# Transformer layer with mixed attention, cross-attention and a 32-expert feed-forward

A Trainium2 kernel in Tile, and a series of changes to it. Each change is traced through the code, then its result is given.

The kernel computes one layer for 256 tokens of 1024 features: delta-rule and differential attention merged by gates, cross-attention, a mixture of 32 experts, and layer norms. The expert phase is a Python loop over 16 pairs: matmuls with one-hot tiles gather up to `CAP` = 64 tokens per expert, the tensor engine runs both projections into PSUM banks, the scalar engine copies results to `Y`, and `add_out` adds the weighted rows to `acc`. Weights arrive by DMAs on the sync queue into tiles from `slot`, which walks the ten entries of `RINGS`; each expert takes four `w1` and two `w2` tiles. Tokens beyond 64 are handled in runtime `tc.If` blocks, by `overflow_in` and `overflow_out` for experts from `ND` on and by `overflow_again`, with weights loaded again on the gpsimd queue, for the first four. The framework derives the semaphores from tile accesses, and a slot changes hands only when every access of its old tile is done.

## The inputs

The reference program's inputs, by name, type and shape:

~~~text
x: float32 [1, 256, 1024]
mem: float32 [1, 256, 1024]
positions: int32 [1, 256]
w_in: float32 [1, 1024, 9232]
diff_lambda_q1: float32 [1, 64]
diff_lambda_k1: float32 [1, 64]
diff_lambda_q2: float32 [1, 64]
diff_lambda_k2: float32 [1, 64]
diff_subln_g: float32 [1, 128]
w_diff_o: float32 [1, 1024, 1024]
gdn_conv_w: float32 [1, 4, 3072]
gdn_A_log: float32 [1, 8]
gdn_dt_bias: float32 [1, 8]
gdn_norm_g: float32 [1, 128]
w_gdn_o: float32 [1, 1024, 1024]
w_mix_o: float32 [1, 1024, 1024]
ln1_g: float32 [1, 1024]
ln1_b: float32 [1, 1024]
w_cq: float32 [1, 1024, 1024]
w_ck: float32 [1, 1024, 1024]
w_cv: float32 [1, 1024, 1024]
w_co: float32 [1, 1024, 1024]
ln2_g: float32 [1, 1024]
ln2_b: float32 [1, 1024]
w_router: float32 [1, 1024, 32]
b_router: float32 [1, 32]
w_exp_in: float32 [1, 32, 1024, 2048]
b_exp_in: float32 [1, 32, 2048]
w_exp_out: float32 [1, 32, 1024, 1024]
b_exp_out: float32 [1, 32, 1024]
ln3_g: float32 [1, 1024]
ln3_b: float32 [1, 1024]
~~~

## The kernel

This version passes the check below. Parts that the changes do not touch are left out, as marked.

~~~python
import math
from contextlib import ExitStack
import numpy as np
import concourse.bacc as bacc
import concourse.bass as bass
import concourse.tile as tile
from concourse import mybir
from concourse.bass_utils import run_bass_kernel_spmd
from concourse.masks import make_identity
from concourse._compat import with_exitstack
F32 = mybir.dt.float32
F32R = mybir.dt.float32r
BF16 = mybir.dt.bfloat16
I32 = mybir.dt.int32
U32 = mybir.dt.uint32
AF = mybir.ActivationFunctionType
OP = mybir.AluOpType
AX = mybir.AxisListType
P = 128
D = 1024
T = 256
NT = T // P
KT = D // P
E = 32
CAP = 64
HD = 8
NB = (2, 3, 3)
NRING = (3, 3, 3)
NG = 2
ND = 4
DP = 8
ALPHA = 2.0 ** 0.25
LAMBDA_INIT = 0.8 - 0.6 * math.exp(0.0)
NEG = -1.0e30
BIG = 3.0e38
ROPE_THETA = 500000.0
ROT = 16
DQ, DK, DV, GQ, GK, GV, GZ, GB, GA, GTA, GTB = (
    0, 1024, 2048, 3072, 4096, 5120, 6144, 7168, 7176, 7184, 8208)
@with_exitstack
def layer_kernel(ctx, tc, a, out, dbg=None):
    nc = tc.nc
    dbg = dbg or {}
    def probe(name, src):
        if name in dbg:
            nc.sync.dma_start(dbg[name], src)
    PSUM = bass.MemoryType.PSUM
    left, right = ExitStack(), ExitStack()
    def pool(stack, name, bufs=1, side="left"):
        return stack.enter_context(tc.tile_pool(name=name, bufs=bufs, side=side, reuse_waits="tile"))
    stP = ExitStack()
    pg = stP.enter_context(tc.tile_pool(name="pg", bufs=NB[0], space=PSUM))
    pj = stP.enter_context(tc.tile_pool(name="pj", bufs=NB[1], space=PSUM))
    pp = stP.enter_context(tc.tile_pool(name="pp", bufs=NB[2], space=PSUM))
    keep = pool(ctx, "keep")
    ring = pool(ctx, "ring", bufs=NRING[0])
    def gbank(name):
        return pg.tile([P, 512], F32, tag="pg", name=name)
    def jbank(name):
        return pj.tile([P, 512], F32, tag="pj", name=name)
    def bank(name):
        return pp.tile([P, 512], F32, tag="pp", name=name)
    def v4(ps):
        return ps.rearrange("p (u c) -> p u c", u=4)
    def v2(ps, n=2):
        return ps.rearrange("p (u c) -> p u c", u=2)
# ... lines 67 to 75 left out
    def wchunk(view, name, parts=1):
        w = ring.tile([P, 8, 512], F32, tag="ring", name=name)
        n = 512 // parts
        for c in range(0, 512, n):
            nc.sync.dma_start(w[:, :, c:c + n], view[:, :, c:c + n])
        return w
    def sq(name, half):
        return a[name][0].rearrange("(k p) n -> p k n", p=P)[:, :, half * 512:half * 512 + 512]
    def split_load(dst, src, name):
        h, l = dst
        raw = ring.tile([P, KT, T], F32, tag="ring", name=name + "raw")
        for q in range(2):
            ks = slice(4 * q, 4 * q + 4)
            nc.sync.dma_start(raw[:, ks], src[:, ks])
            if q == 0 and name == "xT":
                nc.sync.dma_start(feat, a["feat"])
        for q in range(2):
            ks = slice(4 * q, 4 * q + 4)
# ... lines 94 to 96 left out
    def hl_tile(p, tag, name):
        t = p.tile([P, 2, 8, T], F32R, tag=tag, name=name)
        return t[:, 0], t[:, 1]
    feat = wk.tile([P, 8 * 16 + 96 + 2], F32, name="feat")
# ... lines 101 to 103 left out
    rows = tp.tile([P, 16 + 256], F32, tag="u", name="rows")
    alog, dtb = rows[:, 0:8], rows[:, 8:16]
    lamv = rows[:, 16:272].rearrange("p (i d) -> p i d", i=4)
    posi = wk.tile([P, NT], I32, name="posi")
    xT = hl_tile(A0, "xT", "xT")
    xraw = split_load(xT, a["xT"], "xT")
    ws0 = [wchunk(w_in[0], "w_g00", 2)]
    nc.sync.dma_start(rows, a["rows"].to_broadcast([P, 16 + 256]))
    nc.sync.dma_start(posi, a["positions"].rearrange("o (t p) -> p (o t)", p=P))
    upper = wk.tile([P, P], F32, name="upper")
    nc.sync.dma_start(upper, a["masks"][:, 0:P])
    msk = mk.tile([P, 3 * P + 7 * 32], F32, name="msk")
    nc.sync.dma_start(msk, a["masks"][:, P:])
    ident = keep.tile([P, P], F32, name="ident")
    make_identity(nc, ident)
    iota_s = keep.tile([P, T], F32, name="iota_s")
    nc.gpsimd.iota(iota_s, pattern=[[1, T]], base=0, channel_multiplier=0,
                   allow_small_or_imprecise_dtypes=True)
    Gt = keep.tile([P, NT, E], F32, name="Gt")
    posm = keep.tile([P, NT, E], F32, name="posm")
    cnt_i = keep.tile([1, E], I32, name="cnt_i")
    ones = wk.tile([P, P], F32, name="ones")
    nc.gpsimd.memset(ones, 1.0)
    def rsqrt(p, v, n, tag, steps=3):
        h = p.tile([P, n], I32, tag=tag + "h", name=tag + "h")
        nc.vector.tensor_scalar(h, v.bitcast(I32), 1, None, op0=OP.arith_shift_right)
        s = p.tile([P, n], I32, tag=tag + "s", name=tag + "s")
        nc.vector.tensor_scalar(s, h, -1.0, float(0x5F3759DF), op0=OP.mult, op1=OP.add)
        y = s.bitcast(F32)
        t = p.tile([P, n], F32, tag=tag + "t", name=tag + "t")
        r = p.tile([P, n], F32, tag=tag + "r", name=tag + "r")
# ... lines 135 to 143 left out
    abT = tp.tile([16, T], F32, tag="th", name="abT")
# ... lines 145 to 148 left out
    ab = wk.tile([P, NT, 16], F32, name="ab")
    nc.vector.tensor_copy(ab, ps_ab2[:, 0:32].rearrange("p (t n) -> p t n", t=NT))
    nc.vector.tensor_scalar(convw, convw, 0.5, None, op0=OP.mult)
    def split(raw, shape, name):
        h = hl.tile(shape, F32R, tag="wh", name=name + "h")
        l = hl.tile(shape, F32R, tag="wl", name=name + "l")
        nc.scalar.activation(h, raw, AF.Copy)
        nc.vector.tensor_tensor(l, raw, h, op=OP.subtract)
        return h, l
    def proj_fm(ps, src, w, cb, name):
        h, l = split(w[:, :, cb * P:(cb + 1) * P], [P, KT, P], f"{name}{cb}")
        for k in range(KT):
            nc.tensor.matmul(ps, h[:, k, :], src[0][:, k, :], start=k == 0, stop=False)
            nc.tensor.matmul(ps, h[:, k, :], src[1][:, k, :], start=False, stop=False)
            nc.tensor.matmul(ps, l[:, k, :], src[0][:, k, :], start=False, stop=k == KT - 1)
    def proj_tm(src, w, c0, n, name, alloc=jbank):
# ... lines 165 to 176 left out
        return pss
    def fm_chunk(src, view, name, half, done):
        w = wchunk(view, f"w_{name}{half}")
        def part(pr):
            ps = jbank(f"ps_{name}{half}{pr}")
            for j in range(2):
                proj_fm(ps[:, j * T:(j + 1) * T], src, w, pr * 2 + j, f"w{name}{half}")
            j0 = half * 4 + pr * 2
            done(slice(j0, j0 + 2), v2(ps))
        return [lambda: part(0), lambda: part(1)]
    def fm_pairs(src, view, name, done):
        for half in range(2):
            for part in fm_chunk(src, view(half), name, half, done):
                part()
    def gate_chunk(c):
        i, half = c // 2, c % 2
        return fm_chunk(xT, w_in[14 + c], f"gt{i}", half, lambda js, ps: nc.scalar.activation(
            gates[i][:, js, :], ps, AF.Tanh, scale=0.5))
    goT = hl_tile(A0, "goT", "goT")
    gates = [A0.tile([P, 8, T], F32, tag=f"gate{i}", name=f"gate{i}") for i in range(2)]
# ... lines 197 to 199 left out
    def split_evac(dst, hs, ts, ps, scale, name):
        h, l = dst[0][:, hs, ts], dst[1][:, hs, ts]
        nc.scalar.activation(h, ps, AF.Copy, scale=scale)
        nc.vector.scalar_tensor_tensor(l, ps, scale, h, op0=OP.mult, op1=OP.subtract)
    B32 = [slice(32 * b, 32 * b + 32) for b in range(4)]
    def cmask(i):
        return msk[:, None, 3 * P + 32 * i:3 * P + 32 * i + 32].to_broadcast([P, 4, 32])
    def c4(ps):
        return ps[:, 0:128].rearrange("p (u c) -> p u c", u=4)
    def turn(dst, src):
        nc.vector.transpose(dst.rearrange("p u c -> p (u c)"), src.rearrange("p u c -> p (u c)"))
    def diag(ps, l, r):
        for u in range(4):
            for b in range(4):
                nc.tensor.matmul(ps[B32[b], u * 32:u * 32 + 32], l[B32[b], u, :], r[B32[b], u, :],
                                 start=True, stop=True, tile_position=(32 * b, 32 * b))
    units = [(hl_, c) for hl_ in range(2) for c in range(2)]
    marks = []
    def gdn_proj(g, extra=()):
        res = []
        ws = [ws0.pop() if ws0 else wchunk(w_in[2 * g], f"w_g{g}0"), wchunk(w_in[2 * g + 1], f"w_g{g}1")]
        for i in range(3):
            dst = gp.tile([P, 2, T], F32, tag="qkv"[i] + "T", bufs=2, name=f"{'qkv'[i]}T{g}")
            u = tp.tile([P, 2, T], F32, tag="u", name=f"u{g}{i}")
            for hh in range(2):
# ... lines 225 to 229 left out
                for tau in (2, 1, 0):
                    sh = 3 - tau
                    m1 = nc.vector.scalar_tensor_tensor(y[:, sh:], ps[:, :T - sh], convw[:, blk, tau:tau + 1],
                                                   y[:, sh:], op0=OP.mult, op1=OP.add)
                if not marks:
                    marks.extend((m0, m1))
            th = tp.tile([P, 2, T], F32, tag="th", name=f"th{g}{i}")
# ... lines 237 to 241 left out
        zs = gp.tile([P, NT, 2 * P], F32, tag="zs", bufs=2, name=f"zs{g}")
# ... lines 243 to 248 left out
    def gdn_chain(g, QT, KTt, VT, zs):
        H = [2 * g, 2 * g + 1]
        Hs = slice(2 * g, 2 * g + 2)
        ps_n = gbank(f"ps_n{g}")
        for i, src in enumerate((QT, KTt)):
            s2 = tp.tile([P, 2, T], F32, tag="th", name=f"s2_{i}{g}")
# ... lines 255 to 260 left out
        ss = gp.tile([P, 2, NT, 2], F32, tag="ss", name=f"ss{g}")
# ... lines 262 to 265 left out
        bk = gp.tile([P, NT, 2], F32, tag="bk", name=f"bk{g}")
        nc.vector.tensor_tensor(bk, beta[:, :, Hs], rk, op=OP.mult)
        bk2 = gp.tile([P, NT, 2], F32, tag="bk2", name=f"bk2{g}")
        nc.vector.tensor_tensor(bk2, bk, rk, op=OP.mult)
        nbkg = gp.tile([P, 2], F32, tag="nbkg", name=f"nbkg{g}")
        nc.vector.scalar_tensor_tensor(nbkg, bk2[:, 1, :], -1.0, eG[:, 1, Hs], op0=OP.mult, op1=OP.mult)
        psT = gbank(f"psT{g}")
        for u, (hh, c) in enumerate(units):
            gcol = gdec[:, c, H[hh]:H[hh] + 1]
            sl = psT[:, u * P:(u + 1) * P]
            nc.tensor.matmul(sl, gcol.to_broadcast([P, P]), upper, start=True, stop=False)
            nc.tensor.matmul(sl, identb, m_decT, start=False, stop=True)
        qkT = gp.tile([P, 4, P], F32, tag="qkT", name=f"qkT{g}")
        for u, (hh, c) in enumerate(units):
            nc.scalar.activation(qkT[:, u, :], psT[:, u * P:(u + 1) * P], AF.Exp,
                                 bias=Gn[:, c, H[hh]:H[hh] + 1])
        psD = gbank(f"psD{g}")
        for u, (hh, c) in enumerate(units):
            gcol = gdec[:, c, H[hh]:H[hh] + 1]
            sl = psD[:, u * P:(u + 1) * P]
            nc.tensor.matmul(sl, gcol.to_broadcast([P, P]), upper, start=True, stop=False)
            nc.tensor.matmul(sl, identb, m_dec, start=False, stop=True)
        L = gp.tile([P, 4, P], F32, tag="L", name=f"L{g}")
        for u, (hh, c) in enumerate(units):
            nc.scalar.activation(L[:, u, :], psD[:, u * P:(u + 1) * P], AF.Exp,
                                 bias=Gc[:, c, H[hh]:H[hh] + 1], scale=-1.0)
        ps_kk = gbank(f"ps_kk{g}")
        for u, (hh, c) in enumerate(units):
            kx = KTt[:, hh, c * P:(c + 1) * P]
            nc.tensor.matmul(ps_kk[:, u * P:(u + 1) * P], kx, kx, start=True, stop=True)
        for u, (hh, c) in enumerate(units):
            nc.vector.scalar_tensor_tensor(L[:, u, :], ps_kk[:, u * P:(u + 1) * P],
                                           bk2[:, c, hh:hh + 1], L[:, u, :], op0=OP.mult, op1=OP.mult)
        Lc, Rc, Tc = (gp.tile([P, 4, 32], F32, tag=n, name=f"{n}{g}") for n in ("Lc", "Rc", "Tc"))
        for b in range(4):
            if b % 2:
                nc.vector.tensor_copy(Lc[B32[b]], L[B32[b], :, B32[b]])
            else:
                nc.scalar.activation(Lc[B32[b]], L[B32[b], :, B32[b]], AF.Copy)
        turn(Rc, Lc)
# ... lines 306 to 309 left out
        R = gp.tile([P, 4, P], F32, tag="R", name=f"R{g}")
# ... lines 311 to 314 left out
        kx = gp.tile([P, 4, P], F32, tag="kx", name=f"kx{g}")
# ... lines 316 to 321 left out
        vb = gp.tile([P, 4, P], F32, tag="vb", name=f"vb{g}")
# ... lines 323 to 330 left out
        for n in range(4):
            p1 = gbank(f"p1_{g}_{n}")
            diag(p1, Lc, Rc)
            W = gp.tile([P, 4, 32], F32, tag="W", name=f"W{g}_{n}")
# ... lines 335 to 346 left out
        W = gp.tile([P, 4, 32], F32, tag="W", name=f"W{g}_4")
# ... lines 348 to 361 left out
        T6 = gp.tile([P, 4, 64], F32, tag="T6", name=f"T6{g}")[0:64]
# ... lines 363 to 365 left out
        W6 = gp.tile([P, 4, 64], F32, tag="W6", name=f"W6{g}")[0:64]
# ... lines 367 to 371 left out
        go = gp.tile([P, NT, 2, P], F32, tag="go", name=f"go{g}")
# ... lines 373 to 378 left out
        vw = gp.tile([P, 4, P], F32, tag="vw", name=f"vw{g}")
# ... lines 380 to 386 left out
        S = gp.tile([P, 2, P], F32, tag="T6", name=f"S{g}")
# ... lines 388 to 397 left out
        v1 = gp.tile([P, 2, P], F32, tag="W6", name=f"v1{g}")
# ... lines 399 to 407 left out
        gss = gp.tile([P, NT, 2], F32, tag="gss", name=f"gss{g}")
        for c in range(NT):
            for hh in range(2):
                j = tp.tile([P, P], F32, tag="same", bufs=1, name=f"gj{g}{c}{hh}")
                nc.scalar.activation(j, go[:, c, hh, :], AF.Square, accum_out=gss[:, c, hh:hh + 1])
        rq2 = gp.tile([P, NT, 2], F32, tag="rq2", name=f"rq2{g}")
# ... lines 414 to 417 left out
        gsc = gp.tile([P, NT, 2], F32, tag="gsc", name=f"gsc{g}")
# ... lines 419 to 428 left out
    def diff_v(g2):
        w = wchunk(w_in[12 + g2], f"w_dv{g2}")
        dv = dp.tile([P, NT, 512], F32, tag="dv", bufs=1, name=f"dv{g2}")
        pss = proj_tm(xT, w, 0, 512, f"dv{g2}")
        for t in range(NT):
            nc.scalar.activation(dv[:, t], pss[t], AF.Copy)
        return dv
    def diff_qk(g):
        w = wchunk(w_in[8 + g], f"w_d{g}")
        dT = dp.tile([P, 4, T], F32, tag="dT", bufs=1, name=f"dT{g}")
        pss = proj_tm(xT, w, 0, 512, f"d{g}")
        for t in range(NT):
            nm = f"d{g}{t}"
            tok = dp.tile([P, 512], F32, tag="tok", name="tok" + nm)
# ... lines 443 to 447 left out
            r4 = dp.tile([P, 4, 8, 8], F32, tag="r4", bufs=1, name="r4" + nm)
# ... lines 449 to 461 left out
    def diff_attn(g, dT, dv):
        do = dp.tile([P, NT, 2, P], F32, tag="do", bufs=1, name=f"do{g}")
        dss = dp.tile([P, NT, 2], F32, tag="dss", bufs=1, name=f"dss{g}")
        for hh in range(2):
            h = 2 * g + hh
            ex = dp.tile([P, 2, 2, T], F32, tag="ex", name=f"ex{h}")
            mx = dp.tile([P, 2, 2], F32, tag="mx", name=f"mx{h}")
            se = dp.tile([P, 2, 2], F32, tag="se", name=f"se{h}")
# ... lines 470 to 494 left out
            pT = dp.tile([P, 3, P], F32, tag="pT", name=f"pT{h}")
# ... lines 496 to 501 left out
            for t in range(NT):
                j = tp.tile([P, P], F32, tag="same", bufs=1, name=f"dj{h}{t}")
# ... lines 504 to 514 left out
    with tc.issue_after(marks[1].ins), tc.issue_after(marks[0].ins):
        beta = wk.tile([P, NT, HD], F32, name="beta")
        gdec = wk.tile([P, NT, HD], F32, name="gdec")
# ... lines 518 to 520 left out
        spx = wk.tile([P, NT, HD], F32, name="spx")
        spa = wk.tile([P, NT, HD], F32, name="spa")
        spu = wk.tile([P, NT, HD], F32, name="spu")
# ... lines 524 to 541 left out
        Gc = wk.tile([P, NT, HD], F32, name="Gc")
        Gn = wk.tile([P, NT, HD], F32, name="Gn")
        eG = wk.tile([P, NT, HD], F32, name="eG")
        eGl = wk.tile([P, NT, HD], F32, name="eGl")
# ... lines 546 to 551 left out
        identb = wk.tile([P, P], BF16, name="identb")
        nc.scalar.activation(identb, ident, AF.Copy)
        addm = wk.tile([P, 3, P], BF16, name="addm")
# ... lines 555 to 557 left out
        lprod = tp.tile([P, 2, 64], F32, tag="th", name="lprod")
        nc.vector.tensor_tensor(lprod[:, 0, :], lamv[:, 0, :], lamv[:, 1, :], op=OP.mult)
        nc.vector.tensor_tensor(lprod[:, 1, :], lamv[:, 2, :], lamv[:, 3, :], op=OP.mult)
        lsum = wk.tile([P, 2], F32, name="lsum")
        nc.vector.tensor_reduce(lsum, lprod, axis=AX.X, op=OP.add)
        nc.scalar.activation(lsum, lsum, AF.Exp)
        nlam = wk.tile([P, 1], F32, name="nlam")
# ... lines 565 to 567 left out
        posf = wk.tile([P, NT], F32, name="posf")
        nc.vector.tensor_copy(posf, posi)
        invf = np.power(np.float32(ROPE_THETA), -np.arange(0, ROT, 2, dtype=np.float32) / np.float32(ROT))
        ang = wk.tile([P, NT, 8], F32, name="ang")
        for i in range(8):
            nc.vector.tensor_scalar(ang[:, :, i], posf, float(invf[i]), None, op0=OP.mult)
        rr = wk.tile([P, NT, 8], F32, name="rr")
        rn = wk.tile([P, NT, 8], F32, name="rn")
        MAGIC = 12582912.0
        TWO_PI = 2.0 * math.pi
# ... lines 578 to 588 left out
        PI_LO = 3.1415925
        nc.vector.tensor_scalar(rr, rr, PI_LO, -PI_LO, op0=OP.min, op1=OP.max)
        nc.vector.tensor_scalar(rn, rn, PI_LO, -PI_LO, op0=OP.min, op1=OP.max)
        sin = wk.tile([P, NT, 8], F32, name="sin")
        cos = wk.tile([P, NT, 8], F32, name="cos")
# ... lines 594 to 596 left out
    for g in range(4):
# ... lines 598 to 602 left out
        if g < 3:
            cur = gdn_proj(g + 1, gate_chunk(g) if g < NG else ())
    for c in range(NG, 4):
        for part in gate_chunk(c):
# ... lines 607 to 614 left out
    def load_ln(name, p, tag):
        gb = p.tile([P, 2, D], F32, tag=tag, bufs=1, name=name + "_gb")
        nc.gpsimd.dma_start(gb[:, 0], a[name + "_g"].to_broadcast([P, D]))
        nc.gpsimd.dma_start(gb[:, 1], a[name + "_b"].to_broadcast([P, D]))
        return gb
    memT = hl_tile(mp_, "memT", "memT")
    xt = mp_.tile([P, NT, D], F32, tag="xt", name="xt")
    nc.gpsimd.dma_start(xt, a["x"][0].rearrange("(t p) d -> p t d", p=P))
    wr = mp_.tile([P, KT, E], F32, name="wr")
    br = mp_.tile([P, E], F32, name="br")
    wrs = mp_.tile([P, 2, E], F32, name="wrs")
    wrb = mp_.tile([P, KT, E], F32, name="wrb")
    lsum = mp_.tile([P, E], F32, name="lsum_r")
    lshift = mp_.tile([P, E], F32, name="lshift")
    lgx = mp_.tile([P, NT, E + 4], F32, name="lgx")
    m8 = mp_.tile([P, NT, 8], F32, name="m8")
    Mk = mp_.tile([P, NT, E], F32, name="Mk")
    rest = mp_.tile([P, NT, E + 4], F32, name="rest")
    nm = mp_.tile([P, NT], F32, name="nm")
    s4 = mp_.tile([P, NT], F32, name="s4")
    mT = hl_tile(mq_, "mT", "mT")
    mkT = mq_.tile([P, 8, T], F32, name="mkT")
    ln1 = load_ln("ln1", mq_, "ln")
    def merge_a(js, ps):
        nc.vector.scalar_tensor_tensor(gates[0][:, js, :], gates[0][:, js, :], 1.0, ps, op0=OP.add, op1=OP.mult)
    def merge_b(js, ps):
        g0, g1 = gates[0][:, js, :], gates[1][:, js, :]
        nc.vector.scalar_tensor_tensor(g1, g1, 1.0, ps, op0=OP.add, op1=OP.mult)
        nc.vector.tensor_tensor(g0, g0, g1, op=OP.add)
        split_evac(mT, js, slice(0, T), g0, 0.5, "mT")
# ... lines 645 to 649 left out
    x2 = late.tile([P, NT, D], F32, name="x2")
    acc = late.tile([P, NT, D], F32, name="acc")
    ln2T = late.tile([P, KT, 2], F32, name="ln2T")
    nc.gpsimd.dma_start(ln2T, a["ln2_T"])
    def moments(p, halves, tag):
        mv = p.tile([P, NT, 2], F32, tag="ln_mv", name=tag + "_mv")
        for t in range(NT):
            nc.vector.bn_aggr(mv[:, t], halves[:, t].rearrange("p a b -> p (a b)"))
        ve = p.tile([P, NT], F32, tag="ln_ve", name=tag + "_ve")
        nc.vector.tensor_scalar(ve, mv[:, :, 1], 1e-5, None, op0=OP.add)
        rs = rsqrt(p, ve, NT, "ln")
        nb = p.tile([P, NT], F32, tag="ln_nb", name=tag + "_nb")
        nc.vector.scalar_tensor_tensor(nb, mv[:, :, 0], -1.0, rs, op0=OP.mult, op1=OP.mult)
        return rs, nb
    def residual(src, wname, res, dst, done=None):
        st = wk.tile([P, NT, 2, 6], F32, tag="ln_st", name=wname + "st")
# ... lines 666 to 677 left out
    def turned(src, half, done):
        for t in range(NT):
            ps = bank(f"ps_turn{t}")
            for u in range(4):
                k = half * 4 + u
                nc.tensor.transpose(ps[:, u * P:(u + 1) * P], src[:, t, k * P:(k + 1) * P], ident)
            done(slice(half * 4, half * 4 + 4), slice(t * P, (t + 1) * P), v4(ps))
# ... lines 685 to 695 left out
    mv_ = mq_.tile([P, NT, D], F32, tag="ln", name="mv_")
# ... lines 697 to 704 left out
    b1 = late.tile([3 * E, 2 * D], BF16, name="b1")
    sel3 = late.tile([3 * E, E], BF16, name="sel3")
    braw = ring2.tile([3 * E, 2 * D], F32, tag="ring2", name="braw")
    for i in range(3):
        rows = slice(i * E, (i + 1) * E)
        nc.gpsimd.dma_start(braw[rows, :], a["b_exp_in"][0])
        nc.scalar.activation(sel3[rows, :], ident[rows, rows], AF.Copy)
    nc.scalar.activation(b1, braw, AF.Copy)
    for i in (1, 2):
        for j in range(i, 3):
            rows = slice(j * E, (j + 1) * E)
            nc.vector.tensor_tensor(braw[rows, :], braw[rows, :], b1[rows, :], op=OP.subtract)
            nc.scalar.activation(b1[rows, :], braw[rows, :], AF.Copy)
    nc.gpsimd.dma_start(wr, a["w_router"][0].rearrange("(k p) e -> p k e", p=P))
    nc.gpsimd.dma_start(br, a["b_router"].to_broadcast([P, E]))
    nc.vector.tensor_tensor(wrb, wr, ln2T[:, :, 1:2].to_broadcast([P, KT, E]), op=OP.mult)
    nc.vector.tensor_tensor(wr, wr, ln2T[:, :, 0:1].to_broadcast([P, KT, E]), op=OP.mult)
    nc.vector.tensor_reduce(wrs[:, 0], wr.rearrange("p k e -> p e k"), axis=AX.X, op=OP.add)
    nc.vector.tensor_reduce(wrs[:, 1], wrb.rearrange("p k e -> p e k"), axis=AX.X, op=OP.add)
# ... lines 724 to 728 left out
    cqT = mp_.tile([P, 8, T], F32, tag="xt", name="cqT")
    coT = hl_tile(mp_, "memT", "coT")
    def cross(h):
# ... lines 732 to 736 left out
        mx = tp.tile([P, 2], F32, tag="cmx", name=f"cmx{h}")
        se = tp.tile([P, 2], F32, tag="cse", name=f"cse{h}")
        ex = tp.tile([P, 2, T], F32, tag="u", name=f"cex{h}")
# ... lines 740 to 751 left out
        pT = tp.tile([P, 2, T], F32, tag="th", name=f"cpT{h}")
# ... lines 753 to 766 left out
    x2T = mp_.tile([P, 8, T], F32, tag="xt", name="x2T")
    ps_lg = [gbank(f"ps_lg{t}") for t in range(NT)]
    def router(half):
        turned(x2, half, lambda ks, ts, ps: nc.scalar.activation(x2T[:, ks, ts], ps, AF.Copy))
        for t in range(NT):
            for k in range(half * 4, half * 4 + 4):
                nc.tensor.matmul(ps_lg[t][:, 0:E], x2T[:, k, t * P:(t + 1) * P], wr[:, k, :], start=k == 0,
                                 stop=k == KT - 1)
# ... lines 775 to 803 left out
    nc.vector.reciprocal(s4, s4)
    nc.vector.tensor_tensor(Gt, Gt, s4[:, :, None].to_broadcast([P, NT, E]), op=OP.mult)
    nc.vector.tensor_copy(cnt_i, ps[0:1, 128:128 + E])
    probe("Gt", Gt)
# ... lines 808 to 811 left out
    pg = ctx.enter_context(tc.tile_pool(name="pg2", bufs=2, space=PSUM))
    pp = ctx.enter_context(tc.tile_pool(name="pp2", bufs=4, space=PSUM))
    px = ctx.enter_context(tc.tile_pool(name="px2", bufs=2, space=PSUM))
# ... lines 815 to 817 left out
    RINGS = [(ring2, "ring2")] * 3 + [(ring, "ring"), (ring3, "r0"), (ring3, "r1"), (ring, "ring"), (ring, "ring"),
                                      (ring3, "r2"), (ring3, "r3")]
    nslot, last = [0], [None]
    def slot(shape, name):
        p, tag = RINGS[nslot[0] % len(RINGS)]
        nslot[0] += 1
        return p.tile(shape, F32, tag=tag, name=name)
    def fetch(dst, view):
        with tc.issue_after(last[0].ins) if last[0] and nslot[0] <= len(RINGS) else ExitStack():
            last[0] = nc.sync.dma_start(dst, view)
    def echunk(shape, view, name):
        w = slot(shape, name)
        fetch(w, view)
        return w
    w1v = a["w_exp_in"][0].rearrange("e (c k p) n -> e c p k n", k=2, p=P)
    w2v = a["w_exp_out"][0].rearrange("e (c k p) n -> e c p k n", k=4, p=P)
    def w1_views(e):
        return [([P, 2, 2 * D], w1v[e, c]) for c in range(4)]
    def w2_views(e):
        return [([P, 4, D], w2v[e, c]) for c in range(2)]
    BRANCH = (mybir.EngineType.PE, mybir.EngineType.DVE, mybir.EngineType.Activation)
    class Main:
        n, J, W = CAP, 2, 512
        def gate(self, name):
            return gbank(name)
        def bank(self, name):
            return bank(name)
        def tile(self, name):
            return md.tile([P, self.W], F32, tag="h", bufs=3, name=name)
    class Extra(Main):
        n, J, W = 32, 4, 256
        def gate(self, name):
            return px.tile([P, 512], F32, tag="px", name=name)
        bank = gate
        def tile(self, name):
            return md.tile([P, self.W], F32, tag="hx", bufs=3, name=name)
    main, extra = Main(), Extra()
    def gather(v, xg, oh, n, name):
        per = min(KT, 512 // n)
        for k0 in range(0, KT, per):
# ... lines 858 to 862 left out
            for k in range(k0, k0 + per):
                sl = ps[:, (k - k0) * n:(k - k0 + 1) * n]
                if k % 2:
                    nc.vector.tensor_scalar(xg[:, k], sl, ln2T[:, k, 0:1], ln2T[:, k, 1:2], op0=OP.mult, op1=OP.add)
                else:
                    nc.scalar.activation(xg[:, k], sl, AF.Identity, scale=ln2T[:, k, 0:1], bias=ln2T[:, k, 1:2])
    def expert_in(v, e, xg, chunks, nm):
        n, W = v.n, v.W
        ps2 = v.gate("pgt" + nm), v.gate("pup" + nm)
        sel = sel3[:, e:e + 1].to_broadcast([3 * E, n])
        for i, ps in enumerate(ps2):
            for j in range(v.J):
                nc.tensor.matmul(ps[j * n:(j + 1) * n, :W], sel, b1[:, i * D + j * W:i * D + (j + 1) * W],
                                 start=True, stop=False)
        for c, w in enumerate(chunks):
            for i, ps in enumerate(ps2):
                for kk in range(2):
                    for j in range(v.J):
                        nc.tensor.matmul(ps[j * n:(j + 1) * n, :W], xg[:, 2 * c + kk, :],
                                         w[:, kk, i * D + j * W:i * D + (j + 1) * W],
                                         start=False, stop=c == 3 and kk == 1)
        return ps2
    def expert_act(v, ps2, at, nm):
        W = v.W
        pgt, pup = ps2[0][:, :W], ps2[1][:, :W]
        hg, th, hu = v.tile("hg" + nm), v.tile("th" + nm), v.tile("hu" + nm)
# ... lines 889 to 897 left out
    def expert_out(v, at, w2, swap, nm):
        n, J, W = v.n, v.J, v.W
        U = W // P
        at = at.rearrange("p (u c) -> p u c", c=P)
        py = v.bank("py" + nm)
        for c, w in enumerate(w2):
            for kk in range(4):
                k = 4 * c + kk
                for j in range(J):
                    hf = J - 1 - j if swap else j
                    nc.tensor.matmul(py[j * n:(j + 1) * n, :W], at[:, k % U, (k // U) * n:(k // U + 1) * n],
                                     w[:, kk, hf * W:(hf + 1) * W], start=k == 0, stop=k == KT - 1)
        return py[:, :W]
    def add_out(v, ct, y, rows, t, cols, nm):
        pc = v.bank(f"pc{t}" + nm)[:, :cols.stop - cols.start]
        nc.tensor.matmul(pc, ct[rows, t * P:(t + 1) * P], y[rows], start=True, stop=True)
        nc.vector.tensor_tensor(acc[:, t, cols], acc[:, t, cols], pc, op=OP.add)
    def gate_rows(v, og, ct, nm):
        ps = v.bank("pct" + nm)
        for t in range(NT):
            nc.tensor.transpose(ps[:, t * P:(t + 1) * P], og[:, t], ident)
        nc.vector.tensor_copy(ct, ps[:, :T])
    def extra_in(e, w1, base, at, ct, nm):
        n, J = extra.n, extra.J
        oh = md.tile([P, NT, n], F32, tag="ohx", bufs=1, name="oh" + nm)
        og = extra.tile("og" + nm)
        og4 = og.rearrange("p (t j n) -> p t j n", t=NT, j=J)
        xg = md.tile([P, KT, n], F32, tag="xgx", bufs=1, name="xg" + nm)
        nc.vector.tensor_tensor(oh, posm[:, :, e:e + 1].to_broadcast([P, NT, n]),
                                iota_s[:, None, base:base + n].to_broadcast([P, NT, n]), op=OP.is_equal)
        for t in range(NT):
            nc.vector.tensor_tensor(og4[:, t], oh[:, t, None, :].to_broadcast([P, J, n]),
                                    Gt[:, t, e:e + 1, None].to_broadcast([P, J, n]), op=OP.mult)
        gather(extra, xg, oh, n, "xg" + nm)
        gate_rows(extra, og.rearrange("p (t s) -> p t s", t=NT), ct, nm)
        ps2 = expert_in(extra, e, xg, w1, nm)
        expert_act(extra, ps2, at, nm)
    def extra_out(at, ct, w2, nm):
        extra_add(expert_out(extra, at, w2, False, nm), ct, nm)
    def extra_add(py, ct, nm):
        n, J, W = extra.n, extra.J, extra.W
        y = extra.tile("y" + nm)
        nc.scalar.activation(y, py, AF.Copy)
        for t in range(NT):
            for j in range(J):
                add_out(extra, ct, y, slice(j * n, (j + 1) * n), t, slice(j * W, (j + 1) * W), nm)
    def extra_tiles(nm):
        return (md.tile([P, 256], F32, tag="atx", bufs=1, name="at" + nm),
                md.tile([P, T], F32, tag="ctx", bufs=1, name="ct" + nm))
    def overflow_in(e, cnt, w1, w2):
        state = extra_tiles(f"x{e}")
        with tc.If(cnt > CAP):
            with tc.If(cnt > CAP + 32):
                for base in range(CAP + 32, T, 32):
                    nm = f"x{e}_{base}"
                    extra_in(e, w1, base, *state, nm)
                    extra_out(*state, w2, nm)
            extra_in(e, w1, CAP, *state, f"x{e}")
        return state
    def overflow_again(e):
        cnt = nc.values_load(cnt_i[0:1, e:e + 1], engines=BRANCH + (mybir.EngineType.Pool,))
        def again(nm, shape, view):
            w = ring3.tile(shape, F32, tag="r3", name="again" + nm)
            nc.gpsimd.dma_start(w, view)
            return w
        def block(base):
            nm = f"z{e}_{base}"
            state = extra_tiles(nm)
            extra_in(e, (again(nm, s, w) for s, w in w1_views(e)), base, *state, nm)
            py = expert_out(extra, state[0], (again(nm, s, w) for s, w in w2_views(e)), False, nm)
            extra_add(py, state[1], nm)
        with tc.If(cnt > CAP):
            block(CAP)
            with tc.If(cnt > CAP + 32):
                for base in range(CAP + 32, T, 32):
                    block(base)
    def overflow_out(e, cnt, state, w2):
        with tc.If(cnt > CAP):
            extra_out(*state, w2, f"x{e}")
    def prepare(pr):
        e = 2 * pr
        oh = md.tile([P, NT, 2, CAP], F32, tag="oh2", bufs=1, name=f"oh{pr}")
        og = md.tile([P, NT, 3, CAP], F32, tag="og2", bufs=1, name=f"og{pr}")
        for t in range(NT):
            nc.vector.tensor_tensor(oh[:, t], posm[:, t, e:e + 2, None].to_broadcast([P, 2, CAP]),
                                    iota_s[:, None, 0:CAP].to_broadcast([P, 2, CAP]), op=OP.is_equal)
        xg = md.tile([P, KT, 2 * CAP], F32, tag="xg", bufs=1, name=f"xg{pr}")
        gather(main, xg, oh.rearrange("p t n s -> p t (n s)"), 2 * CAP, f"xg{pr}")
        for t in range(NT):
            nc.vector.tensor_tensor(og[:, t, 0:2], oh[:, t], Gt[:, t, e:e + 2, None].to_broadcast([P, 2, CAP]),
                                    op=OP.mult)
            nc.vector.tensor_copy(og[:, t, 2], og[:, t, 0])
        return xg, og
    nxt = prepare(0)
    def acc_start():
        gb = slot([P, 3, D], "ln2_b2")
        fetch(gb[:, 0], a["ln2_g"].to_broadcast([P, D]))
        fetch(gb[:, 1], a["ln2_b"].to_broadcast([P, D]))
        ln2, b2 = gb[:, 0:2], gb[:E, 2]
        fetch(b2, a["b_exp_out"][0])
        ps = bank("ps_gT")
        for t in range(NT):
            nc.tensor.transpose(ps[:E, t * P:(t + 1) * P], Gt[:, t], ident)
        gT = main.tile("gT")[:E, :T]
        nc.scalar.activation(gT, ps[:E, :T], AF.Copy)
        for t in range(NT):
            nc.vector.scalar_tensor_tensor(acc[:, t], x2[:, t], ALPHA, ln2[:, 0], op0=OP.mult, op1=OP.mult)
            nc.vector.scalar_tensor_tensor(acc[:, t], ln2[:, 1], ALPHA, acc[:, t], op0=OP.mult, op1=OP.add)
            for half in range(2):
                hs = slice(half * 512, half * 512 + 512)
                ps = bank(f"ps_b2{t}{half}")
                nc.tensor.matmul(ps, gT[:, t * P:(t + 1) * P], b2[:, hs], start=True, stop=True)
                nc.vector.tensor_tensor(acc[:, t, hs], acc[:, t, hs], ps, op=OP.add)
    for pr in range(E // 2):
        xg, og = nxt
        Y = [md.tile([P, 512], F32, tag=f"Y{i}", bufs=1, name=f"Y{i}_{pr}") for i in range(2)]
        for i in range(2):
            e = 2 * pr + i
            w1 = [echunk(sh, view, f"w1_{e}_{c}") for c, (sh, view) in enumerate(w1_views(e))]
            w2 = [echunk(sh, view, f"w2_{e}_{c}") for c, (sh, view) in enumerate(w2_views(e))]
            nm = f"{e}"
            cnt = nc.values_load(cnt_i[0:1, e:e + 1], engines=BRANCH)
            ps2 = expert_in(main, e, xg[:, :, i * CAP:(i + 1) * CAP], w1, nm)
            state = overflow_in(e, cnt, w1, w2) if e >= ND else None
            at = main.tile("at" + nm)
            expert_act(main, ps2, at, nm)
            py = expert_out(main, at, w2, i == 1, nm)
            for j in range(2):
                rows = slice(j * CAP, (j + 1) * CAP)
                nc.scalar.activation(Y[j ^ i][rows, :], py[rows, :], AF.Copy)
            if i == 1:
                cts = [md.tile([P, T], F32, tag=f"ct{j}", bufs=1, name=f"ct{j}_{pr}") for j in range(2)]
                for j in range(2):
                    gate_rows(main, og[:, :, j:j + 2].rearrange("p t a s -> p t (a s)"), cts[j], f"{pr}_{j}")
                if pr + 1 < E // 2:
                    nxt = prepare(pr + 1)
            if e == 0:
                acc_start()
            if e >= ND:
                overflow_out(e, cnt, state, w2)
        for t in range(NT):
            for half in range(2):
                add_out(main, cts[half], Y[half], slice(0, P), t, slice(half * 512, half * 512 + 512), f"{half}_{pr}")
        if pr == DP:
            for e in range(ND):
                overflow_again(e)
    ln3 = slot([P, 2, D], "ln3")
    nc.sync.dma_start(ln3[:, 0], a["ln3_g"].to_broadcast([P, D]))
    nc.sync.dma_start(ln3[:, 1], a["ln3_b"].to_broadcast([P, D]))
    st = md.tile([P, NT, 2, 6], F32, tag="ln_st", bufs=1, name="ln3st")
    for half in range(2):
        for t in range(NT):
            nc.vector.bn_stats(st[:, t, half], acc[:, t, half * 512:half * 512 + 512])
    rs, nb = moments(md, st, "ln3")
    for t in range(NT):
        for half in range(2):
            hs = slice(half * 512, half * 512 + 512)
            y = acc[:, t, hs]
            nc.scalar.activation(y, y, AF.Identity, scale=rs[:, t:t + 1], bias=nb[:, t:t + 1])
            nc.vector.tensor_tensor(y, y, ln3[:, 0, hs], op=OP.mult)
            nc.vector.tensor_tensor(y, y, ln3[:, 1, hs], op=OP.add)
            nc.sync.dma_start(out[0, t * P:(t + 1) * P, hs], y)
    stE.close()
def masks():
    p, f = np.arange(P)[:, None], np.arange(P)[None]
    q, c = p % 32, np.arange(32)[None]
    def level(s):
        return (q // (2 * s) == c // (2 * s)) & (q // s % 2 == 0) & (c // s % 2 == 1)
    low1 = (q // 2 == c // 2) & (q % 2 == 1) & (c % 2 == 0)
    parts = [f >= p, f < p, f >= p, f > p, q == c, -1 * level(1), -1 * low1] + [level(s) for s in (2, 4, 8, 16)]
    return np.ascontiguousarray(np.concatenate([np.asarray(m, np.float32) for m in parts], 1))
_PLAIN = ["x", "positions", "w_diff_o", "w_gdn_o", "w_mix_o", "ln1_g", "ln1_b", "w_cq", "w_ck", "w_cv", "w_co",
          "ln2_g", "ln2_b", "w_router", "b_router", "w_exp_in", "b_exp_in", "w_exp_out", "b_exp_out", "ln3_g",
          "ln3_b"]
def layout(inputs):
    arr = {n: np.ascontiguousarray(inputs[n]) for n in _PLAIN}
# ... lines 1074 to 1089 left out
    arr["feat"] = np.ascontiguousarray(np.concatenate([
        w[:, GB:GB + 16].reshape(KT, P, 16).transpose(1, 0, 2).reshape(P, 128),
        cw.reshape(4, 24, P).transpose(2, 1, 0).reshape(P, 96),
        np.asarray(inputs["gdn_norm_g"]).T, np.asarray(inputs["diff_subln_g"]).T], 1))
    arr["rows"] = np.ascontiguousarray(np.concatenate([np.asarray(inputs[n]) for n in (
        "gdn_A_log", "gdn_dt_bias", "diff_lambda_q1", "diff_lambda_k1", "diff_lambda_q2", "diff_lambda_k2")], 1))
    return arr
def build(arr, dbg_shapes=None):
    nc = bacc.Bacc("TRN2", target_bir_lowering=False, num_devices=1)
    a = {n: nc.dram_tensor(f"in_{n}_dram", v.shape, mybir.dt.from_np(v.dtype), kind="ExternalInput").ap()
         for n, v in arr.items()}
    out = nc.dram_tensor("out_0_dram", (1, T, D), F32, kind="ExternalOutput").ap()
    dbg = {n: nc.dram_tensor(f"dbg_{n}", s, F32, kind="ExternalOutput").ap()
           for n, s in (dbg_shapes or {}).items()}
    with tile.TileContext(nc) as tc:
        layer_kernel(tc, a, out, dbg)
    return nc
def kernel(**inputs):
    arr = layout(inputs)
    nc = build(arr)
    r = run_bass_kernel_spmd(nc, [{f"in_{n}_dram": v for n, v in arr.items()}], core_ids=[0])
    return r.results[0]["out_0_dram"]
~~~

## The check

Each version is built for the chip and then run in the instruction-level simulator with its race detector on. The run must end, and the outputs must be finite and agree with the reference within bounds. A version can fail by a data race (a PSUM bank conflict among them), a semaphore race, a deadlock, NaN or inf, wrong values, a read of memory that it has not written, or a refusal by the build. The simulator fills memory that was never written with NaN and refuses most reads of bytes that still belong to an earlier tile. Tile gives a tile its slot at its first write; tiles of one tag take their slots in the order in which the code first writes them, while other ready work may be reordered; a deadlock over slots is found when the kernel is built.

## Change 1, to the kernel above

~~~diff
--- before.py
+++ after.py
@@ -1010,6 +1010,10 @@
                 nc.vector.tensor_tensor(acc[:, t, hs], acc[:, t, hs], ps, op=OP.add)
     for pr in range(E // 2):
         xg, og = nxt
+        if pr == E // 2 - 1:
+            ln3 = slot([P, 2, D], "ln3")
+            nc.sync.dma_start(ln3[:, 0], a["ln3_g"].to_broadcast([P, D]))
+            nc.sync.dma_start(ln3[:, 1], a["ln3_b"].to_broadcast([P, D]))
         Y = [md.tile([P, 512], F32, tag=f"Y{i}", bufs=1, name=f"Y{i}_{pr}") for i in range(2)]
         for i in range(2):
             e = 2 * pr + i
@@ -1025,10 +1029,11 @@
             for j in range(2):
                 rows = slice(j * CAP, (j + 1) * CAP)
                 nc.scalar.activation(Y[j ^ i][rows, :], py[rows, :], AF.Copy)
-            if i == 1:
+            if i == (pr < E // 2 - 1):
                 cts = [md.tile([P, T], F32, tag=f"ct{j}", bufs=1, name=f"ct{j}_{pr}") for j in range(2)]
                 for j in range(2):
                     gate_rows(main, og[:, :, j:j + 2].rearrange("p t a s -> p t (a s)"), cts[j], f"{pr}_{j}")
+            if i == 1:
                 if pr + 1 < E // 2:
                     nxt = prepare(pr + 1)
             if e == 0:
~~~

The change adds an `ln3` slot and its two loads at the start of the last pair, keeps the later `ln3`, and builds the last pair's `cts` after its first expert. Two things are to be checked: whether the early `ln3` tile, which nothing reads, gives its `RINGS` slot back, and whether `og` and the `ct0`/`ct1` slots are ready when the earlier `gate_rows` uses them.

Thirty experts have taken six slots each and `acc_start` one, so `nslot[0]` is 181 and the early `ln3` gets entry 181 % 10 = 1 of `RINGS`, tag `ring2`. Its only accesses are its two `nc.sync.dma_start` writes, because the later `ln3 = slot([P, 2, D], "ln3")` rebinds the name before the final norm reads it. A slot is returned when all accesses of its tile are done, and these loads wait for none of the pair's weights. So `w1_31_2`, `w1_31_3` and `w2_31_0`, at 190 to 192, find all three `ring2` slots (the line that makes the pool is left out, but each entry of `NRING` is 3). The later `ln3`, at 194, takes entry 4, `r0`, after `w1_30_2`.

`i == (pr < E // 2 - 1)` means `i == 1` for pairs 0 to 14 and `i == 0` for pair 15. Pair 14 has already called `prepare(15)`, which writes all three columns of `og` for both `t`. The old `ct0` and `ct1` are last read by pair 14's `add_out` matmuls, which need pair 14's `Y` and `cts` and a `pp2` bank. The copy in `gate_rows` waits for those reads, and none of them waits for pair 15.

Verdict: it passes the check.

Result: the version passed the check.

## Change 2, on top of change 1

~~~diff
--- before.py
+++ after.py
@@ -825,9 +825,11 @@
     def fetch(dst, view):
         with tc.issue_after(last[0].ins) if last[0] and nslot[0] <= len(RINGS) else ExitStack():
             last[0] = nc.sync.dma_start(dst, view)
-    def echunk(shape, view, name):
+    def echunk(shape, view, name, parts=1):
         w = slot(shape, name)
-        fetch(w, view)
+        r = shape[1] // parts
+        for k in range(0, shape[1], r):
+            fetch(w[:, k:k + r], view[:, k:k + r])
         return w
     w1v = a["w_exp_in"][0].rearrange("e (c k p) n -> e c p k n", k=2, p=P)
     w2v = a["w_exp_out"][0].rearrange("e (c k p) n -> e c p k n", k=4, p=P)
@@ -1018,7 +1020,7 @@
         for i in range(2):
             e = 2 * pr + i
             w1 = [echunk(sh, view, f"w1_{e}_{c}") for c, (sh, view) in enumerate(w1_views(e))]
-            w2 = [echunk(sh, view, f"w2_{e}_{c}") for c, (sh, view) in enumerate(w2_views(e))]
+            w2 = [echunk(sh, view, f"w2_{e}_{c}", 4 if (e, c) == (E - 1, 1) else 1) for c, (sh, view) in enumerate(w2_views(e))]
             nm = f"{e}"
             cnt = nc.values_load(cnt_i[0:1, e:e + 1], engines=BRANCH)
             ps2 = expert_in(main, e, xg[:, :, i * CAP:(i + 1) * CAP], w1, nm)
@@ -1046,9 +1048,6 @@
         if pr == DP:
             for e in range(ND):
                 overflow_again(e)
-    ln3 = slot([P, 2, D], "ln3")
-    nc.sync.dma_start(ln3[:, 0], a["ln3_g"].to_broadcast([P, D]))
-    nc.sync.dma_start(ln3[:, 1], a["ln3_b"].to_broadcast([P, D]))
     st = md.tile([P, NT, 2, 6], F32, tag="ln_st", bufs=1, name="ln3st")
     for half in range(2):
         for t in range(NT):
~~~

The change removes the `ln3` load after the loop, leaving the last pair's early one, and fetches the last expert's second `w2` chunk in four pieces. Two things are to be checked: whether the twelve weight tiles after `ln3` can all get slots from `RINGS` while `ln3` is held for the final norm, and whether the pieces fill everything `expert_out` reads.

`nslot[0]` is 181 at the last pair (30 experts times six, plus one in `acc_start`), so `ln3` gets entry 1 of `RINGS`, tag `ring2`, and its readers are now the final norm's `tensor_tensor` lines. The weights follow at 182 to 193. `w1_31_2`, `w1_31_3` and `w2_31_0` are 190, 191 and 192, entries 0, 1 and 2, all `ring2`. With `ln3` that makes four tiles for three slots (the line that makes the pool is left out, but each entry of `NRING` is 3).

Expert 31 is not below `ND`, so `overflow_in` reads its `w1` and `w2` inside `with tc.If(cnt > CAP):`, which is scheduled as one unit. `w1_31_2` and `w1_31_3` stay held until that unit is done, and its `extra_out(*state, w2, nm)` needs `w2_31_0`. `ln3` stays held until the final norm, which needs `acc`, hence `Y`, hence `expert_out` over `w2_31_0`. `w2_31_0` waits for one of these three slots, so the circle is closed.

The pieces are complete: `r` is 4 // 4 = 1, and four fetches cover every `kk`. They belong to `w2_31_1`, the tile behind the blocked one, and do not loosen the circle.

Verdict: it deadlocks.

Result: the version deadlocked.

~~~text
DeadlockException: Deadlock detected!
Tile w2_31_0_43802 (needed by I-43803, InstDMACopy from kernel.py::827) is waiting for a slot of tag 'ring2' of pool 'ring2' (bufs=3); all of that tag's slots are held by ln3_42605, w1_31_2_43798, w1_31_3_43800.
If the tiles on a line above must be live at the same time, raise bufs= for their tag or give some of them another tag.
  line 1113, in kernel: nc = build(arr)
  line 1108, in build: with tile.TileContext(nc) as tc:
~~~

## Change 3, to the kernel above

~~~diff
--- before.py
+++ after.py
@@ -825,9 +825,11 @@
     def fetch(dst, view):
         with tc.issue_after(last[0].ins) if last[0] and nslot[0] <= len(RINGS) else ExitStack():
             last[0] = nc.sync.dma_start(dst, view)
-    def echunk(shape, view, name):
+    def echunk(shape, view, name, parts=1):
         w = slot(shape, name)
-        fetch(w, view)
+        r = shape[1] // parts
+        for k in range(0, shape[1], r):
+            fetch(w[:, k:k + r], view[:, k:k + r])
         return w
     w1v = a["w_exp_in"][0].rearrange("e (c k p) n -> e c p k n", k=2, p=P)
     w2v = a["w_exp_out"][0].rearrange("e (c k p) n -> e c p k n", k=4, p=P)
@@ -1013,8 +1015,12 @@
         Y = [md.tile([P, 512], F32, tag=f"Y{i}", bufs=1, name=f"Y{i}_{pr}") for i in range(2)]
         for i in range(2):
             e = 2 * pr + i
+            if e == E - 1:
+                ln3 = slot([P, 2, D], "ln3")
+                nc.sync.dma_start(ln3[:, 0], a["ln3_g"].to_broadcast([P, D]))
+                nc.sync.dma_start(ln3[:, 1], a["ln3_b"].to_broadcast([P, D]))
             w1 = [echunk(sh, view, f"w1_{e}_{c}") for c, (sh, view) in enumerate(w1_views(e))]
-            w2 = [echunk(sh, view, f"w2_{e}_{c}") for c, (sh, view) in enumerate(w2_views(e))]
+            w2 = [echunk(sh, view, f"w2_{e}_{c}", 4 if (e, c) == (E - 1, 1) else 1) for c, (sh, view) in enumerate(w2_views(e))]
             nm = f"{e}"
             cnt = nc.values_load(cnt_i[0:1, e:e + 1], engines=BRANCH)
             ps2 = expert_in(main, e, xg[:, :, i * CAP:(i + 1) * CAP], w1, nm)
@@ -1025,10 +1031,11 @@
             for j in range(2):
                 rows = slice(j * CAP, (j + 1) * CAP)
                 nc.scalar.activation(Y[j ^ i][rows, :], py[rows, :], AF.Copy)
-            if i == 1:
+            if i == 0:
                 cts = [md.tile([P, T], F32, tag=f"ct{j}", bufs=1, name=f"ct{j}_{pr}") for j in range(2)]
                 for j in range(2):
                     gate_rows(main, og[:, :, j:j + 2].rearrange("p t a s -> p t (a s)"), cts[j], f"{pr}_{j}")
+            if i == 1:
                 if pr + 1 < E // 2:
                     nxt = prepare(pr + 1)
             if e == 0:
@@ -1041,9 +1048,6 @@
         if pr == DP:
             for e in range(ND):
                 overflow_again(e)
-    ln3 = slot([P, 2, D], "ln3")
-    nc.sync.dma_start(ln3[:, 0], a["ln3_g"].to_broadcast([P, D]))
-    nc.sync.dma_start(ln3[:, 1], a["ln3_b"].to_broadcast([P, D]))
     st = md.tile([P, NT, 2, 6], F32, tag="ln_st", bufs=1, name="ln3st")
     for half in range(2):
         for t in range(NT):
~~~

The change loads `ln3` before the last expert's weights, splits that expert's second `w2` fetch in four, and builds `cts` after each pair's first expert. Two things are to be checked: whether the six weight tiles after `ln3` find slots in `RINGS` while it stays live, and whether `ct0` and `ct1` are free of the previous pair's `add_out` reads when `gate_rows` writes them.

Before expert 31, `nslot[0]` is 31 * 6 + 1 = 187, so `ln3` gets entry 7 of `RINGS`, tag `ring`. The six weights take 188 to 193: `r2`, `r3`, three times `ring2`, and entry 3, `ring`. Three `ring2` tiles fit three slots, which pass on from `w2_29_1`, `w1_30_0` and `w1_30_1`. In `ring`, with `bufs=NRING[0]` = 3, the tiles are `w1_30_2`, `w2_30_1`, `ln3` and then `w2_31_1`, which can take over the slot of `w1_30_2`. No access of expert 30's weights needs expert 31, so holding `ln3` to the end blocks nothing. The four pieces of `w2_31_1`, one `k` row each, fill it.

`ct0` and `ct1` have `bufs=1`. Their last readers in a pair are the `add_out` matmuls after the `i` loop, two per tile, which use that pair's finished `Y`. The next pair's `gate_rows` copy is the new tile's first write, so it waits for those matmuls, and they wait for nothing in the next pair. `og` was written whole by `prepare` beforehand, and `cts` keeps its tiles until the pair's own `add_out`.

Verdict: it passes the check.

Result: the version passed the check.

## Change 4, on top of change 3

~~~diff
--- before.py
+++ after.py
@@ -1031,7 +1031,7 @@
             for j in range(2):
                 rows = slice(j * CAP, (j + 1) * CAP)
                 nc.scalar.activation(Y[j ^ i][rows, :], py[rows, :], AF.Copy)
-            if i == 0:
+            if i == 1:
                 cts = [md.tile([P, T], F32, tag=f"ct{j}", bufs=1, name=f"ct{j}_{pr}") for j in range(2)]
                 for j in range(2):
                     gate_rows(main, og[:, :, j:j + 2].rearrange("p t a s -> p t (a s)"), cts[j], f"{pr}_{j}")
@@ -1048,6 +1048,9 @@
         if pr == DP:
             for e in range(ND):
                 overflow_again(e)
+    ln3 = slot([P, 2, D], "ln3")
+    nc.sync.dma_start(ln3[:, 0], a["ln3_g"].to_broadcast([P, D]))
+    nc.sync.dma_start(ln3[:, 1], a["ln3_b"].to_broadcast([P, D]))
     st = md.tile([P, NT, 2, 6], F32, tag="ln_st", bufs=1, name="ln3st")
     for half in range(2):
         for t in range(NT):
~~~

The change builds `cts` after each pair's second expert again and adds a second `ln3` slot with its loads after the loop, keeping the first. Two things are to be checked: whether the first `ln3` tile, now unread, releases its slot to later `slot` users, and whether `gate_rows` reads `og` before `prepare` writes the next pair's tile of tag `og2`.

The first `ln3` is allocated at `nslot[0]` = 187, entry 7 of `RINGS`, tag `ring`, and is accessed only by its two loads, since the name is rebound before the final norm. Its slot is returned once both loads have landed. The only later user of that tag is `w2_31_1`, at 193, entry 3; with three slots it can also follow `w1_30_2`, whose reads all belong to expert 30. The second `ln3`, at 194, takes entry 4, `r0`, after `w1_30_3`. Its two loads fill both halves that the norm reads, and nothing allocates from `RINGS` after it. No tile waits for a slot whose release needs that tile.

With `i == 1`, `gate_rows` reads `og` through four transposes, two per `j`, and the code then reaches `prepare(pr + 1)`. Tag `og2` has `bufs=1`, so the new tile's first write waits until those transposes are done. They need a `pp2` bank and `ident`, and the copies behind them need `ct0` and `ct1`, released by the previous pair's `add_out`. None of these depends on the coming `prepare`.

Verdict: it passes the check.

Result: the version passed the check.

## Change 5, on top of change 3

~~~diff
--- before.py
+++ after.py
@@ -1012,13 +1012,13 @@
                 nc.vector.tensor_tensor(acc[:, t, hs], acc[:, t, hs], ps, op=OP.add)
     for pr in range(E // 2):
         xg, og = nxt
+        if pr == E // 2 - 1:
+            ln3 = slot([P, 2, D], "ln3")
+            nc.sync.dma_start(ln3[:, 0], a["ln3_g"].to_broadcast([P, D]))
+            nc.sync.dma_start(ln3[:, 1], a["ln3_b"].to_broadcast([P, D]))
         Y = [md.tile([P, 512], F32, tag=f"Y{i}", bufs=1, name=f"Y{i}_{pr}") for i in range(2)]
         for i in range(2):
             e = 2 * pr + i
-            if e == E - 1:
-                ln3 = slot([P, 2, D], "ln3")
-                nc.sync.dma_start(ln3[:, 0], a["ln3_g"].to_broadcast([P, D]))
-                nc.sync.dma_start(ln3[:, 1], a["ln3_b"].to_broadcast([P, D]))
             w1 = [echunk(sh, view, f"w1_{e}_{c}") for c, (sh, view) in enumerate(w1_views(e))]
             w2 = [echunk(sh, view, f"w2_{e}_{c}", 4 if (e, c) == (E - 1, 1) else 1) for c, (sh, view) in enumerate(w2_views(e))]
             nm = f"{e}"
@@ -1031,7 +1031,7 @@
             for j in range(2):
                 rows = slice(j * CAP, (j + 1) * CAP)
                 nc.scalar.activation(Y[j ^ i][rows, :], py[rows, :], AF.Copy)
-            if i == 0:
+            if i == 1:
                 cts = [md.tile([P, T], F32, tag=f"ct{j}", bufs=1, name=f"ct{j}_{pr}") for j in range(2)]
                 for j in range(2):
                     gate_rows(main, og[:, :, j:j + 2].rearrange("p t a s -> p t (a s)"), cts[j], f"{pr}_{j}")
~~~

The change moves the single `ln3` load from before the last expert to the start of the last pair, and builds `cts` after each pair's second expert. Two things are to be checked: whether `RINGS` can supply all twelve of that pair's weight tiles while `ln3` is held until the final norm, and whether `gate_rows` finishes with `og` before `prepare` reuses the `og2` slot.

The last pair begins with `nslot[0]` at 30 * 6 + 1 = 181, so `ln3` takes entry 1 of `RINGS`, tag `ring2`. Expert 30's weights take 182 to 187 and expert 31's 188 to 193. Entries 0, 1 and 2 of the next lap, at 190 to 192, go to `w1_31_2`, `w1_31_3` and `w2_31_0`. All three are `ring2`, which has three slots (each entry of `NRING` is 3), and `ln3` keeps one of them.

`w2_31_0` therefore waits for `ln3`, `w1_31_2` or `w1_31_3`. The two `w1` tiles are read inside `overflow_in`'s `with tc.If(cnt > CAP):`, one scheduling unit whose inner block calls `extra_out(*state, w2, nm)`; it cannot go before `w2_31_0` is loaded. `ln3` is last read in the final norm, behind `acc`, behind the last `add_out`, behind `Y`, behind `expert_out` with `w2_31_0`. Each holder waits for the tile that waits for it.

`gate_rows` reads `og` by four transposes ahead of `prepare(pr + 1)`, and the one `og2` slot passes on only after them, so that place holds. The slots alone leave the build with no order.

Verdict: it deadlocks.

Result: the version deadlocked.

~~~text
DeadlockException: Deadlock detected!
Tile w2_31_0_43792 (needed by I-43793, InstDMACopy from kernel.py::827) is waiting for a slot of tag 'ring2' of pool 'ring2' (bufs=3); all of that tag's slots are held by ln3_42605, w1_31_2_43788, w1_31_3_43790.
If the tiles on a line above must be live at the same time, raise bufs= for their tag or give some of them another tag.
  line 1113, in kernel: nc = build(arr)
  line 1108, in build: with tile.TileContext(nc) as tc:
~~~
